# A change to a kernel

A Trainium2 kernel in Tile. Each change is traced through the code before it is run; then its result is given, and at the end why.

## The inputs

From the reference program:

~~~python
D_MODEL = 2048
BATCH = 1
SEQ = 256
DEPTH = 1
D_CONV = D_MODEL // 2
CONV_GROUPS = 16
CONV_WIDTH = 3
D_ATTN = D_MODEL - D_CONV
N_HEADS = 8
HEAD_DIM = D_ATTN // N_HEADS
D_MIX = D_CONV + D_ATTN
D_IN = 4 * D_CONV + 4 * D_ATTN
MOBA_BLOCK = 256
MOBA_TOPK = 3
Q_CHUNK = 64
EPS = 1e-6
CONV_WIDTH_2 = D_MODEL // 2
CONV_KERNEL = 31
SSM_WIDTH = D_MODEL // 2
SSM_GROUP = 16
SSM_GROUPS = SSM_WIDTH // SSM_GROUP
SSM_STATE = 64
N_BRANCHES = 2
IN_WIDTH = 2 * CONV_WIDTH_2 + SSM_WIDTH + N_BRANCHES * D_MODEL
PEER_HEADS = 8
PEER_KEYS = 128
PEER_EXPERTS = PEER_KEYS * PEER_KEYS
PEER_QDIM = 256
PEER_HALF = PEER_QDIM // 2
PEER_TOPK = 16
PEER_TOKEN_BLOCK = 128
RMS_EPS = 1e-6
LN_EPS = 1e-5
DT_MIN = 1e-3
DT_MAX = 1e-1
_drawn_inputs = setup_inputs
def setup_inputs(seed=0):
    out = dict(first_inputs(seed))
    for name, value in second_inputs(seed + 1).items():
        if name != "x":
            out[name + "_2"] = value
    return out
def setup_inputs(seed=0):
    import zlib
    import numpy as np
    out = dict(_drawn_inputs(seed))
    spreads = {}
    factors = {'norm_mix_2': 3.772,
     'b_gate_2': 26.162,
     'conv_b_dw_2': 13.373,
     'conv_ln_g_2': 13.105,
     'conv_ln_b_2': 24.348,
     'ssm_a_re_2': 64.0,
     'ssm_a_im_2': 19.653,
     'ssm_log_dt_2': 20.602,
     'ssm_b_re_2': 31.662,
     'ssm_b_im_2': 31.44,
     'ssm_c_re_2': 32.6,
     'ssm_c_im_2': 30.749,
     'norm_final_2': 20.167,
     'norm_ffn_2': 13.841}
    for name, (base, spread) in spreads.items():
        noise = np.random.default_rng([zlib.crc32(name.encode()), seed]).standard_normal(out[name].shape)
        drawn = base * np.exp(spread * noise) if base else spread * noise
        out[name] = __import__('jax').numpy.asarray(drawn.astype(out[name].dtype))
    for name, factor in factors.items():
        out[name] = (out[name] * factor).astype(out[name].dtype)
    return out
~~~

## The kernel

This version passes the check below. Parts that the changes do not touch are left out, as marked.

~~~python
from contextlib import ExitStack
import numpy as np
import concourse.bass as bass
import concourse.tile as tile
from concourse import mybir
from concourse._compat import with_exitstack
from concourse.masks import make_identity
F32 = mybir.dt.float32
F32R = mybir.dt.float32r
U32 = mybir.dt.uint32
I32 = mybir.dt.int32
AF = mybir.ActivationFunctionType
ALU = mybir.AluOpType
AX = mybir.AxisListType
P = 128
T = 256
D = 2048
KT = 16
NH = 8
EPS = 1e-6
LN_EPS = 1e-5
NEG = -1e30
GROUPS = [(0, 32), (32, 32), (64, 16), (80, 8), (88, 4)]
NS_ = 92
NT = T - NS_
TPS = 2048 // NT
def FV(ap):
    return ap.bitcast(F32)
PCOLS = [
    ("g1", 16), ("convw", 24), ("qg", 1), ("kg", 1), ("cog", 8), ("aog", 8),
    ("g2", 16), ("bgate", 32), ("cwdw", 248), ("cbdw", 8), ("lng", 8), ("lnb", 8),
    ("are", 32), ("aim", 32), ("ldt", 32), ("ssmd", 8), ("gffn", 16),
]
NPAR = sum(n for _, n in PCOLS)
class Weave:
    def __init__(self):
        self.gens = []
        self.free = []
        self.fine = []
        self.paced = []
        self.pace, self.paced_credit = 0.74 * 2350, 0
        self.credit = 0
        self.fine_credit = 0
    def add(self, gen, free=False):
        (self.free if free else self.gens).append(gen)
    def run(self, budget):
        for gen in list(self.free):
            cost = 0
            while cost is not None:
                try:
                    cost = next(gen)
# ... lines 52 to 54 left out
        self.credit = min(self.credit + budget, budget)
        for gen in list(self.gens):
            while self.credit > 0:
                try:
                    cost = next(gen)
# ... lines 60 to 65 left out
    def run_paced(self):
        for gen in list(self.paced):
            self.paced_credit = min(self.paced_credit + self.pace, self.pace)
            while self.paced_credit > 0:
                try:
                    cost = next(gen)
                except StopIteration:
                    self.paced.remove(gen)
                    break
                if cost is None:
                    break
                self.paced_credit -= cost
    def run_fine(self, budget):
        self.fine_credit = min(self.fine_credit + budget, budget)
        for gen in list(self.fine):
            while self.fine_credit > 0:
                try:
                    self.fine_credit -= next(gen)
                except StopIteration:
                    self.fine.remove(gen)
                    break
    def drain(self):
        while self.gens or self.free or self.fine:
            self.credit = 0
            self.run_fine(1e9)
            self.run(1e9)
        self.credit = 0
    def finish(self, gen):
        for _ in gen:
            pass
        for q in (self.gens, self.free, self.fine, self.paced):
            if gen in q:
                q.remove(gen)
@with_exitstack
def body(ctx, tc, xT, par, wst, kst, bblk, cblk, gfin, uexp, vexp, out):
    nc = tc.nc
    big = ctx.enter_context(tc.tile_pool(name="big", bufs=1))
    psp = ctx.enter_context(tc.tile_pool(name="psp", bufs=1, space=bass.MemoryType.PSUM))
    drp = ctx.enter_context(tc.tile_pool(name="drp", bufs=1, space=bass.MemoryType.DRAM))
    ctx.enter_context(tc.manual_schedule())
    S = {}
    def slots(ks, dt=F32):
        for k in ks:
            S[k] = big.tile([P, 1024 if k in (24, 25) else 2048], dt, tag=f"s{k}", name=f"s{k}")
        return [S[k] for k in ks]
    B = [psp.tile([P, 512], F32, name=f"b{i}") for i in range(8)]
    prm = big.tile([P, NPAR], F32, name="prm")
    ident = big.tile([P, P], F32, name="ident")
    onesm = big.tile([P, P], F32, name="onesm")
    mask = big.tile([P, P], F32, name="mask")
    small = big.tile([P, 128], F32, name="small")
# ... lines 117 to 120 left out
    RAW, HI, LO = slots(range(0, 3)), slots(range(3, 6), F32R), slots(range(6, 8), F32R)
    slots([24, 25])
    LDH, LDL = 2, 1
    WU = 192
# ... lines 125 to 127 left out
    n_v = [0]
    hi_of = lambda i: HI[i % len(HI)]
    lo_of = lambda i: LO[i % len(LO)]
    EARLY = []
    w_free, w_slot = [], {}
    def raw_of(i):
        return RAW[i % 3] if i < WU else EARLY[i - WU] if i < WU + 3 else S[w_slot[i]]
    def raw_free(i):
        if i < WU:
            return i - 3 < ws["lo"]
        if i < WU + 3:
            return bool(EARLY)
        if i < WU + 6:
            return i - 6 < ws["lo"]
        return bool(w_free)
    def w_release(i):
        k = w_slot.pop(i, None)
        if k is not None:
            w_free.append(k)
    def w_load():
        i = ws["dma"]
        if i >= WU + 3:
            w_slot[i] = i - WU - 3 if i < WU + 6 else w_free.pop(0)
        src, dst_view = order[i]
        nc.sync.dma_start(dst_view(raw_of(i)), src)
        ws["dma"] += 1
    def w_hi():
        i = ws["hi"]
        if i not in whole:
            nc.scalar.activation(hi_of(i), raw_of(i), AF.Copy)
        ws["hi"] += 1
    def w_lo():
        i = ws["lo"]
        if i not in whole:
            nc.vector.tensor_tensor(out=lo_of(i), in0=raw_of(i), in1=FV(hi_of(i)), op=ALU.subtract)
        ws["lo"] += 1
    def w_loads():
        while ws["dma"] < len(order) and raw_free(ws["dma"]):
            w_load()
    def w_ahead(i):
        last = len(order) - 1
        w_loads()
        while ws["lo"] <= min(i + LDL, last) and ws["dma"] > ws["lo"]:
            if ws["hi"] <= ws["lo"]:
                w_hi()
            w_lo()
            w_loads()
        while ws["hi"] <= min(i + LDH, last) and ws["dma"] > ws["hi"]:
            w_hi()
# ... lines 177 to 179 left out
    for kind, j in plan:
# ... lines 181 to 186 left out
    TMPS = S[24]
    NRING = 4
    free_units = [S[25][:, k * T:(k + 1) * T] for k in range(4)]
    free_pairs = []
    def tmp():
        k = tcur["n"]
        tcur["n"] = (k + 1) % NRING
        return TMPS[:, k * T:(k + 1) * T]
    def hold(n=1):
        return (free_units if n == 1 else free_pairs).pop(0)
    def drop(ap, n=1):
        (free_units if n == 1 else free_pairs).append(ap)
# ... lines 199 to 204 left out
        for _ in parts or ():
# ... lines 206 to 212 left out
    def flush():
        while pend:
            pend.pop(0)()
    def mm_k(ps, wh, wl, xs, ks, start, stop, woff=0):
        n = len(ks)
        for j, k in enumerate(ks):
            a, b = wh[:, woff + j * P:woff + (j + 1) * P], wl[:, woff + j * P:woff + (j + 1) * P]
            xh, xl = xs(k)
            nc.tensor.matmul(ps, a, xh, start=(start and j == 0), stop=False)
            nc.tensor.matmul(ps, a, xl, start=False, stop=False)
            nc.tensor.matmul(ps, b, xh, start=False, stop=(stop and j == n - 1))
    def mm_perm(ps, wh, wl, xs, perm):
        for j, k in enumerate(perm):
            a, b = wh[:, k * P:(k + 1) * P], wl[:, k * P:(k + 1) * P]
            xh, xl = xs(k)
            nc.tensor.matmul(ps, a, xh, start=(j == 0), stop=False)
            nc.tensor.matmul(ps, a, xl, start=False, stop=False)
            nc.tensor.matmul(ps, b, xh, start=False, stop=(j == len(perm) - 1))
            if j % 4 == 3:
                yield
    def mm_wide(ps, wh, wl, xs2, perm):
        if ps.shape[-1] == T:
            yield from mm_perm(ps, wh, wl, lambda k: (xs2(k)[:, :T], xs2(k)[:, T:]), perm)
            return
        for j, k in enumerate(perm):
            a, b = wh[:, k * P:(k + 1) * P], wl[:, k * P:(k + 1) * P]
            x2 = xs2(k)
            nc.tensor.matmul(ps, a, x2, start=(j == 0), stop=False)
            nc.tensor.matmul(ps[:, :T], b, x2[:, :T], start=False, stop=(j == len(perm) - 1))
            if j % 4 == 3:
                yield
    def total(ps, dst=None):
        if ps.shape[-1] == T:
            return ps
        t = tmp()
        nc.scalar.activation(t, ps[:, T:], AF.Copy)
        dst = t if dst is None else dst
        nc.vector.tensor_tensor(out=dst, in0=ps[:, :T], in1=t, op=ALU.add)
        return dst
    def copy_to(ps, dst):
        if ps.shape[-1] == T:
            nc.scalar.activation(dst, ps, AF.Copy)
        else:
            total(ps, dst)
        return dst
    def hl2(slots):
        def f(k):
            return slots[k // 4][:, (k % 4) * 512:(k % 4 + 1) * 512]
        return f
    def hl_view(slots):
        def f(k):
            s = slots[k // 4]
            o = (k % 4) * 512
            return s[:, o:o + T], s[:, o + T:o + 512]
        return f
    def t_view(slots):
        def f(k):
            return slots[k // 8][:, (k % 8) * T:(k % 8 + 1) * T]
        return f
    def split_to(src, xh, xl):
        nc.scalar.activation(xh, src, AF.Copy)
        nc.vector.tensor_tensor(out=xl, in0=src, in1=FV(xh), op=ALU.subtract)
# ... lines 275 to 291 left out
    rbuf = big.tile([P, T], F32, name="rbuf")
    NS = [B[6][:, 0:64], B[7][:, 0:64]]
    sqsum = big.tile([P, T], F32, name="sqsum")
    def sum_tokens(sq, start, stop):
        for tt in range(2):
            nc.tensor.matmul(NS[tt], sq[:, tt * P:(tt + 1) * P], onesm[:, 0:64], start=start, stop=stop)
    def need_sqrt():
        nc.scalar.activation(small[:, 127:128], eps_t, AF.Sqrt)
    def norm_hl(xv, gain, hv, scratch, fill=None):
        c = small[:, 96:106]
        m, s, r, u = c[:, 0:2], c[:, 2:4], c[:, 4:6], c[:, 6:8]
        V = nc.vector
# ... lines 304 to 309 left out
        V.tensor_tensor(out=u, in0=r, in1=r, op=ALU.mult)
        V.tensor_tensor(out=u, in0=u, in1=m, op=ALU.mult)
        V.tensor_scalar(u, u, -0.5, 1.5, op0=ALU.mult, op1=ALU.add)
        V.tensor_tensor(out=r, in0=r, in1=u, op=ALU.mult)
# ... lines 314 to 371 left out
    NB = B[7]
# ... lines 373 to 386 left out
    MB = [0]
    banks = [0, 1, 2]
    def mmbank():
        MB[0] = (MB[0] + 1) % len(banks)
        return B[banks[MB[0]]][:, :T]
    def mmbank2(wide=True):
        MB[0] = (MB[0] + 1) % len(banks)
        b = B[banks[MB[0]]]
        return b if wide else b[:, :T]
    AUX = [0]
    def aux():
        AUX[0] = (AUX[0] + 1) % 2
        return B[3 + AUX[0]]
# ... lines 400 to 402 left out
        def f():
            q = copy_to(ps, sl(q_s, j))
            sq = hold()
            nc.scalar.activation(sq, q, AF.Square)
            def g():
                yield None
                for tt in range(2):
                    nc.tensor.matmul(B[5 + tt][:, j * 64:(j + 1) * 64], sq[:, tt * P:(tt + 1) * P], onesm[:, 0:64],
                                     start=True, stop=True)
                drop(sq)
            weave.add(g(), True)
# ... lines 414 to 435 left out
        def f():
            vt = hold()
            copy_to(ps, vt)
            def g():
                yield None
                pv = NB[:, (j % 2) * T:(j % 2 + 1) * T]
                for tt in range(2):
                    nc.tensor.transpose(pv[:, tt * P:(tt + 1) * P], vt[:, tt * P:(tt + 1) * P], ident)
                drop(vt)
                yield None
                nc.scalar.activation(sl(v_s, j), pv, AF.Copy)
            weave.add(g(), True)
        return f
    ATN = B[6]
    def q_scale():
        yield None
        yield None
        t0 = small[:, 24:40]
        for tt in range(2):
            nc.scalar.activation(t0[:, tt * 8:tt * 8 + 8], B[5 + tt].rearrange("p (h c) -> p h c", h=8)[:, :, 0],
                                 AF.Sqrt, scale=1.0 / P, bias=eps_t)
        nc.vector.reciprocal(rq, t0)
        nc.vector.tensor_scalar(rq, rq, P ** -0.5, None, op0=ALU.mult)
# ... lines 459 to 461 left out
        for _ in range(g):
# ... lines 463 to 507 left out
    def ev_copy(ps, dst):
        def f():
            copy_to(ps, dst)
        return f
# ... lines 512 to 515 left out
            def g():
                w = [col["convw"][:, j * 3 + k:j * 3 + k + 1] for k in range(3)]
                t = tmp()
                nc.vector.tensor_scalar(t, u, w[2], None, op0=ALU.mult)
                nc.vector.scalar_tensor_tensor(
                    out=t[:, 1:], in0=u[:, :T - 1], scalar=w[1], in1=t[:, 1:], op0=ALU.mult, op1=ALU.add)
                nc.vector.scalar_tensor_tensor(
                    out=t[:, 2:], in0=u[:, :T - 2], scalar=w[0], in1=t[:, 2:], op0=ALU.mult, op1=ALU.add)
                nc.scalar.activation(u, t, AF.Copy)
                yield 1300
            weave.add(g(), True)
        return f
    SQB = B[6][:, T:512]
# ... lines 529 to 534 left out
            def g():
                yield None
                nc.tensor.matmul(SQB, onesm, sq, start=(j == 0), stop=(j == 7))
                drop(sq)
                if j == 7:
                    yield None
                    yield from rstd(SQB, 1.0 / 1024, EPS, rconv)
            weave.add(g(), True)
        return f
    rconv = big.tile([P, T], F32, name="rconv")
    def ev_z(ps, src, gain, r, j, k):
        def f():
            z = tmp()
            nc.scalar.activation(z, total(ps, z), AF.Silu)
            u = sl(src, j)
            nc.vector.scalar_tensor_tensor(
                out=u, in0=u, scalar=gain[:, j:j + 1], in1=r, op0=ALU.mult, op1=ALU.mult)
            nc.vector.tensor_tensor(out=u, in0=u, in1=z, op=ALU.mult)
            split_to(u, *yv(k))
        return f
    decay = big.tile([P, 32], F32, name="decay")
    pi2 = small[:, 63:64]
    cpr3 = [S[23][:, k * 1024:(k + 1) * 1024].rearrange("p (s c) -> p s c", s=32) for k in range(2)]
    tabd = drp.tile([32, P, 2, T], F32, name="tabd")
    nc.gpsimd.memset(pi2, float(np.pi / 2))
    def ssm_params():
        sp = S[15]
        cnt = [0]
        V = nc.vector
        def new(n=32):
            o = cnt[0]
            cnt[0] += n
            return sp[:, o:o + n]
        def ts(out, a, s1, op0, s2=None, op1=None):
            if op1 is None:
                V.tensor_scalar(out, a, s1, None, op0=op0)
            else:
                V.tensor_scalar(out, a, s1, s2, op0=op0, op1=op1)
        def tt(out, a, b, op):
            V.tensor_tensor(out=out, in0=a, in1=b, op=op)
        MAGIC = 12582912.0
        A, M_, SU = ALU.add, ALU.mult, ALU.subtract
# ... lines 577 to 618 left out
        lr, li, den, t, cr, ci = new(), new(), new(), new(), new(), new()
# ... lines 620 to 635 left out
        G = nc.gpsimd.tensor_tensor
# ... lines 637 to 692 left out
    for kind, j in plan[3:]:
# ... lines 694 to 734 left out
    xd = drp.tile([2, P, 2048], F32, name="xd")
# ... lines 736 to 740 left out
    def bload(ct):
        nc.scalar.dma_start(bexp[ct % 2], bblk[ct])
# ... lines 743 to 751 left out
    WB, YB, LB = B[2:6], B[6], B[7]
    ncre = S[25].rearrange("p (s c) -> p s c", s=32)
    def tload(s):
        nc.scalar.dma_start(tabs[s % 4].rearrange("p (c t) -> p c t", c=2), tabd[s])
    def ssm():
# ... lines 757 to 762 left out
        M_, A, SU = ALU.mult, ALU.add, ALU.subtract
# ... lines 764 to 891 left out
        while ssm_gen in weave.gens:
# ... lines 893 to 915 left out
    def ev_u(ps, j):
        def f():
            nc.scalar.activation(sl(uA, j), ps, AF.Copy)
            ssm_ready[0] += 1
        return f
    def ev_glu(ps, j):
        def f():
            s = tmp()
            nc.scalar.activation(s, ps, AF.Sigmoid)
            nc.vector.tensor_tensor(out=sl(glu, j), in0=sl(glu, j), in1=s, op=ALU.mult)
            conv_ready[0] += 1
        return f
    def ev_gate(ps, dst, j):
        def f():
            nc.scalar.activation(dst, ps, AF.Sigmoid, bias=col["bgate"][:, j:j + 1])
        return f
# ... lines 932 to 957 left out
    def ev_vg(pss, j):
        def f():
            s = tmp()
            nc.scalar.activation(s, pss[1], AF.Sigmoid)
            nc.vector.tensor_tensor(out=s, in0=pss[0], in1=s, op=ALU.mult)
            nc.vector.tensor_tensor(out=g1(j), in0=s, in1=g1(j), op=ALU.mult)
        return f
    def ev_co(pss, j):
        def f():
            for k in range(2):
                e = 2 * j + k
                nc.vector.tensor_tensor(out=g0(e), in0=pss[k], in1=g0(e), op=ALU.mult)
                nc.vector.tensor_tensor(out=g0(e), in0=g0(e), in1=g1(e), op=ALU.add)
                split_to(g0(e), *mv(e))
        return f
    def two(pss, xs):
        def f(wh, wl):
            for k in range(2):
                mm_k(pss[k], wh, wl, xs, range(8), True, True, woff=k * 1024)
        return f
    for j in range(KT):
# ... lines 979 to 985 left out
    for j in range(KT):
        ps = mmbank2(1 and j < KT - 1)
        residual_step(ps, j, xv, hl2(h_s), allk)
    flush()
    weave.drain()
    banks[:] = [0, 1, 2]
    p_s = slots(range(14, 18), F32R)
    pv, pv2 = hl_view(p_s), hl2(p_s)
    slots([11, 12, 13, 18, 19, 20, 21, 22, 23])
    xd2 = drp.tile([2, P, 2048], F32, name="xd2")
    xrow = drp.tile([NS_, D], F32, name="xrow")
    hrow = drp.tile([NS_, D], F32, name="hrow")
    sd = drp.tile([4, 64, D], F32, name="sd")
    lists = [drp.tile([P, 2, n], F32, name=f"li{n}") for _, n in GROUPS[2:]]
    NSP = 6
    STAY = [16, 16, 16, 16, 4]
    assert 16 * NSP + sum(STAY) == NT
    gd = drp.tile([16, P, NSP, 8, 16], F32, name="gd")
    for c in range(2):
        nc.gpsimd.dma_start(xd2[c], x_s[c])
    todo = list(range(4))
    def transpose(pb, view, dst, q):
        for d in range(4):
            nc.tensor.transpose(pb[:, d * P:(d + 1) * P], view(4 * q + d)[:, 0:P], ident)
        return lambda: nc.scalar.activation(dst[:, q * 512:(q + 1) * 512], pb, AF.Copy)
    def fill(part):
        for f in [transpose(b, xv, S[19], todo.pop(0)) for b in (B[3], B[4])]:
            f()
    n_s = [S[20], S[21]]
    norm_hl(xv, col["gffn"], pv, n_s, fill=fill)
    EARLY.extend(slots([8, 9, 10]))
    nc.gpsimd.dma_start(xrow, S[19][0:NS_, :])
    nv = t_view(n_s)
    scor = [S[22], S[23]]
# ... lines 1020 to 1023 left out
    def act_at(i):
        s = S[ring[i // TPS % len(ring)]]
        return s[:, i % TPS * NT:(i % TPS + 1) * NT]
    iota = big.tile([P, P], F32, name="iota")
    ones_i = scr[:, 0:P].bitcast(I32)
    nc.gpsimd.iota(ones_i, pattern=[[1, P]], base=0, channel_multiplier=0)
    nc.gpsimd.tensor_copy(iota, ones_i)
    def transposes():
        for q in range(4):
            f = transpose(B[6 + q % 2], nv, S[18], q)
            yield None
            f()
        nc.gpsimd.dma_start(hrow, S[18][0:NS_, :])
        rows(0)
# ... lines 1038 to 1040 left out
    def scores():
        for h in range(NH):
# ... lines 1043 to 1045 left out
            for tt in range(2):
                for c in range(2):
                    o = (tt * 2 + c) * P
                    nc.tensor.matmul(pb[:, o:o + P], q_ready[2 * h + c][:, tt * P:(tt + 1) * P],
                                     keys[:, (2 * h + c) * P:(2 * h + c + 1) * P], start=True, stop=True)
            yield None
            for tt in range(2):
                nc.scalar.activation(sl(scor[tt], h), pb[:, tt * T:(tt + 1) * T], AF.Copy)
            s_ready[0] += 1
    s_ready = [0]
    o_ = [0]
    def cut(n):
        o_[0] += n
        return scr[:, o_[0] - n:o_[0]]
    st = cut(256).rearrange("p (h c k) -> p h c k", h=8, c=2)
    ix = cut(256).bitcast(U32).rearrange("p (h c k) -> p h c k", h=8, c=2)
    ixf = cut(256).rearrange("p (h c k) -> p h c k", h=8, c=2)
    best = cut(128).rearrange("p (h k) -> p h k", h=8)
    pos = cut(128).bitcast(U32).rearrange("p (h k) -> p h k", h=8)
    ab = cut(256).rearrange("p (c h k) -> p c h k", c=2, h=8)
    abr = cut(256)
    abu = abr.bitcast(U32).rearrange("p (c h k) -> p c h k", c=2, h=8)
    gat = cut(128).rearrange("p (h k) -> p h k", h=8)
    idx = cut(256).rearrange("p (c h k) -> p c h k", c=2, h=8)
    gsum = cut(16)
    def top16(vals, inds, src, work):
        V = nc.vector
        return [
            lambda: V.max(out=vals[:, 0:8], in_=src),
            lambda: V.max_index(out=inds[:, 0:8], in_max=vals[:, 0:8], in_values=src),
            lambda: V.match_replace(out=work, in_to_replace=vals[:, 0:8], in_values=src, imm_value=-3.0e38),
            lambda: V.max(out=vals[:, 8:16], in_=work),
            lambda: V.max_index(out=inds[:, 8:16], in_max=vals[:, 8:16], in_values=work)]
    flat = lambda ap: ap.rearrange("p h k -> p (h k)")
    LCOL = [0, 64, 128, 160, 176]
    ids = mask.bitcast(U32)
    by_part = lambda ap, hs: ap.rearrange("p (q h j) -> p h q j", q=4, h=8)[:, hs]
    parts4 = lambda ap: ap.rearrange("p h (q j) -> p h q j", q=4)
    def number(h):
        hs = slice(h, h + 4)
        nc.vector.scalar_tensor_tensor(out=ab[:, 0, hs], in0=idx[:, 0, hs], scalar=float(P), in1=idx[:, 1, hs],
                                       op0=ALU.mult, op1=ALU.add)
        nc.vector.tensor_copy(by_part(ids, hs), parts4(ab[:, 0, hs]))
    def hand_to(c, g, k0=0, k1=None):
        t0, n = GROUPS[g]
        Q = P // n
        K = P // Q
        k1 = K if k1 is None else k1
        src = abr[:, P:2 * P] if c else ids
        dst = rbuf[:, LCOL[g] + c * K:LCOL[g] + c * K + K]
        dst = dst if c else dst.bitcast(U32)
        if g < 2:
            for q in range(Q):
                nc.gpsimd.dma_start(dst[n * q:n * q + n, k0:k1], src[t0:t0 + n, K * q + k0:K * q + k1])
            return
        li = lists[g - 2][:] if c else lists[g - 2].bitcast(U32)
        nc.gpsimd.dma_start(li.rearrange("(q t) c k -> t c q k", t=n)[:, c],
                            src[t0:t0 + n, :].rearrange("p (q k) -> p q k", q=Q))
        nc.gpsimd.dma_start(dst, li[:, c])
    told = set()
    def picks(tt, h):
        V = nc.vector
        hs = slice(h, h + 4)
        V.tensor_copy(ixf[:, hs], ix[:, hs])
        V.tensor_scalar(abu[:, 0, hs], pos[:, hs], 4, None, op0=ALU.logical_shift_right)
        V.tensor_scalar(abu[:, 1, hs], pos[:, hs], 15, None, op0=ALU.bitwise_and)
        V.tensor_copy(ab[:, :, hs], abu[:, :, hs])
        yield 900
        o4 = scor[tt].rearrange("p (h a b) -> p h a b", h=8, a=16)
        for c in range(2):
            for q in range(4):
                V.tensor_tensor(out=o4[:, h + q], in0=ab[:, c, h + q, :, None].to_broadcast([P, 16, 16]),
                                in1=iota[:, None, 0:16].to_broadcast([P, 16, 16]), op=ALU.is_equal)
            for q in range(4):
                V.tensor_tensor(out=o4[:, h + q], in0=o4[:, h + q],
                                in1=ixf[:, h + q, c, None, :].to_broadcast([P, 16, 16]), op=ALU.mult)
            V.tensor_reduce(out=idx[:, c, hs, :], in_=o4[:, hs], axis=AX.X, op=ALU.add)
            yield 3900
    def topk():
        V = nc.vector
        for tt in range(2):
            for h in range(NH + 1):
                while h < NH and s_ready[0] <= h:
                    yield None
                chains = []
                if h < NH:
                    w2 = tmp()
                    for c in range(2):
                        src = scor[tt][:, h * T + c * P:h * T + (c + 1) * P]
                        chains.append(top16(st[:, h, c, :], ix[:, h, c, :], src, w2[:, c * P:(c + 1) * P]))
                if h > 0:
# ... lines 1137 to 1166 left out
            if tt == 0:
                V.tensor_copy(by_part(abr[:, P:2 * P], slice(0, 8)), parts4(gat))
                for g in range(len(GROUPS)):
                    hand_to(1, g)
                told.add("gates")
            yield None
            pb = B[5]
            for n, src in enumerate((gat, idx[:, 0], idx[:, 1])):
                nc.tensor.transpose(pb[:, n * P:(n + 1) * P], flat(src), ident)
            yield None
            for n, dst in enumerate((gT, i1T, i2T)):
                nc.scalar.activation(dst[:, tt * P:(tt + 1) * P], pb[:, n * P:(n + 1) * P], AF.Copy)
            nc.scalar.activation(ngT[:, tt * P:(tt + 1) * P], pb[:, 0:P], AF.Copy, scale=-1.0)
            yield None
        weave.fine.append(gb_gen)
    stg = [S[23], S[11]]
    kept = []
    GB = [B[6], B[7]]
    oh = [[S[22][:, (8 * n + k) * P:(8 * n + k + 1) * P] for k in range(8)] for n in range(2)]
    pend_g = []
    def stage(n):
        return stg[n % 2] if n < NSP else kept[n - NSP]
    def by_expert(n):
        return stage(n).rearrange("p (i t) -> p i t", i=P)
    def gbuild():
        retired.update([13, 18])
        free_b[:] = [b for b in free_b if b not in retired]
        kept.extend(slots([9]) + [stg[0], None, None, S[24][:, 0:4 * P]])
        for t4 in range(NT // 4):
            pb = GB[t4 % 2]
            t = NS_ + t4 * 4
            if t4 == 4 * (NSP + 2):
                while retired & set(flying):
                    next(sp_gen)
                kept[2:4] = slots([18, 13])
            nc.vector.tensor_tensor(
                out=S[22][:, (t % 8) * P:(t % 8 + 4) * P].rearrange("p (t j) -> p t j", t=4),
                in0=iota[:, None, :].to_broadcast([P, 4, P]),
                in1=i2T[:, t:t + 4, None].to_broadcast([P, 4, P]), op=ALU.is_equal)
            for q in range(4):
                o, tq = oh[1][(t + q) % 8], slice(t + q, t + q + 1)
                if q < 2:
                    nc.scalar.activation(o, iota, AF.Abs, scale=-1.0, bias=i1T[:, tq])
                    nc.scalar.activation(o, o, AF.Relu, scale=ngT[:, tq], bias=gT[:, tq])
                else:
                    nc.vector.tensor_scalar(o, iota, i1T[:, tq], gT[:, tq], op0=ALU.is_equal, op1=ALU.mult)
            yield 1350
            pend_g.append((t4, pb))
            if len(pend_g) > 1:
                gmm(*pend_g.pop(0))
            if t4 == 4 * NSP + 5:
                gload(0, nc.scalar)
                gload(1, nc.scalar)
        while pend_g:
            gmm(*pend_g.pop(0))
            yield 500
    def gmm(t4, pb):
        n = t4 // 4
        sg = by_expert(n).rearrange("p i t -> p t i")
        for q in range(4):
            t = NS_ + t4 * 4 + q
            nc.tensor.matmul(pb[:, q * P:(q + 1) * P], oh[0][t % 8], oh[1][t % 8], start=True, stop=True)
        nc.scalar.activation(sg[:, (t4 % 4) * 4:(t4 % 4) * 4 + 4, :],
                             pb.rearrange("p (t i) -> p t i", t=4), AF.Copy)
        if t4 % 4 == 3 and n < NSP:
            nc.scalar.dma_start(gd[:, :, n].rearrange("b p i t -> p b i t"),
                                by_expert(n).rearrange("p (b i) t -> p b i t", b=16))
    gblk = lambda b: S[11][:, b % 2 * 1024:b % 2 * 1024 + NSP * P].rearrange("p (n i t) -> p n i t", n=NSP, i=8)
    def gload(b, eng):
        eng.dma_start(gblk(b), gd[b])
    def weigh(i):
        a = act_at(i)
        a3 = a[:, 0:16 * NSP].rearrange("p (n t) -> p n t", n=NSP)
        nc.vector.tensor_tensor(out=a3, in0=a3, in1=gblk(i // 8)[:, :, i % 8, :], op=ALU.mult)
        t0 = 16 * NSP
        for n, w in enumerate(STAY):
            r = a[:, t0:t0 + w]
            nc.vector.tensor_tensor(out=r, in0=r, in1=by_expert(NSP + n)[:, i, :], op=ALU.mult)
            t0 += w
        if i % 8 == 7 and i // 8 + 2 < 16:
            gload(i // 8 + 2, nc.gpsimd)
    x_rep, gaddr = S[19], rbuf.bitcast(U32)
    AHEAD = 4
    dots = sqsum
    batches = [(g, k) for g, (_, n) in enumerate(GROUPS) for k in range(0, n, 4)]
    items = []
    for j in range(len(batches) + 1):
        pair = [("u", j), ("v", j - 1)]
        if 0 < j < len(batches) - 1 and batches[j][0] != batches[j - 1][0]:
            pair.reverse()
        for kind, m in pair:
            if 0 <= m < len(batches):
                items += [(kind, batches[m][0], batches[m][1] + k) for k in range(4)]
    free_b, flying, retired = [], [], set()
    DCOL = [0, 32, 64, 80, 88]
    n_gathered = [0]
    def gathers():
        while free_b and n_gathered[0] < len(items):
            kind, g, k = items[n_gathered[0]]
            if "all" not in told and not ("first" in told and g == 0 and k < 16):
                return
            b = free_b.pop(0)
            nc.gpsimd.indirect_dma_start(
                out=S[b][:], out_offset=None, in_=uexp if kind == "u" else vexp,
                in_offset=bass.IndirectOffsetOnAxis(ap=gaddr[:, LCOL[g] + k:LCOL[g] + k + 1], axis=0))
            flying.append(b)
            n_gathered[0] += 1
    def rows(g):
        t0, n = GROUPS[g]
        for q in range(P // n):
            nc.gpsimd.dma_start(x_rep[n * q:n * q + n, :], hrow[t0:t0 + n, :])
    def sp_start():
        assert ws["n"] == WU
        slots([6, 5, 7, 18, 3, 4])
        free_b.extend([6, 5, 7, 18])
        w_free.extend([3, 4])
        gathers()
        weave.paced.append(sp_gen)
    def sparse():
        V = nc.vector
        more = [12, 13]
        for _ in range(AHEAD):
            gathers()
            yield None
        V.memset(sel, 0.0)
        for g, (t0, n) in list(enumerate(GROUPS))[2:]:
            V.tensor_reduce(out=sel[:, NS_ * (g - 2) + t0:NS_ * (g - 2) + t0 + n],
                            in_=ident.rearrange("p (q t) -> p t q", t=n), axis=AX.X, op=ALU.add)
        late, sums = [], []
        acc_s = None
        for m, (kind, g, k) in enumerate(items):
            t0, n = GROUPS[g]
            while n_gathered[0] <= m or (kind == "v" and "gates" not in told):
                gathers()
                yield None
            b = flying.pop(0)
            buf = S[b]
            dots_, acts = [dots[:, o + DCOL[g]:o + DCOL[g] + n] for o in (0, P)]
            if kind == "u":
                V.tensor_tensor_reduce(out=buf, in0=buf, in1=x_rep, scale=1.0, scalar=0.0,
                                       op0=ALU.mult, op1=ALU.add, accum_out=dots_[:, k:k + 1])
                if k % 4 == 3:
                    late.append((m + 2, acts[:, k - 3:k + 1], dots_[:, k - 3:k + 1]))
            else:
                a = acts[:, k:k + 1]
                if k % 4 == 0:
                    a4, o = acts[:, k:k + 4], LCOL[g] + n + k
                    V.tensor_tensor(out=a4, in0=a4, in1=rbuf[:, o:o + 4], op=ALU.mult)
                if g == 0 and k == 0:
                    acc_s = slots([10])[0]
                if g == len(GROUPS) - 1 and k == 0:
                    acc_s = slots([19])[0]
                if k == 0:
                    V.tensor_scalar(acc_s, buf, a, None, op0=ALU.mult)
                else:
                    V.scalar_tensor_tensor(out=acc_s, in0=buf, scalar=a, in1=acc_s, op0=ALU.mult, op1=ALU.add)
            while late and m >= late[0][0]:
                _, dst, src = late.pop(0)
                nc.scalar.activation(dst, src, AF.Gelu_apprx_tanh)
            if b not in retired:
                free_b.append(b)
            if more and s_ready[0] == NH:
                slots(more)
                free_b.extend(more)
                more = []
            gathers()
            if kind == "u" and k == n - 1 and g < len(GROUPS) - 1:
                rows(g + 1)
            if kind == "v" and k == n - 1:
                if g < 2:
                    for q in range(4):
                        nc.gpsimd.dma_start(sd[q, t0:t0 + n, :], acc_s[n * q:n * q + n, :])
                else:
                    sums.append((m + (6 if g == 2 else 3), g, acc_s))
            if kind == "v" and k == n - 1 and g == 2:
                while n_v[0] <= 7 * TPS:
                    yield None
                y_rows.append(slots([15])[0][0:NS_, :])
                nc.gpsimd.dma_start(y_rows[0], xrow)
            if sums and m == sums[0][0]:
                yield 2350
                yield from join_rows(*sums.pop(0)[1:])
            yield 2350
        y = y_rows[0]
        gb = [S[b] for b in (5, 6, 7, 12)]
        quarters = [gb[q][0:64, :] for q in range(4)]
        for q in range(4):
            nc.gpsimd.dma_start(quarters[q], sd[q])
        for _ in range(3):
            yield None
        yield from join_rows(*sums.pop(0)[1:])
        for q in range(4):
            V.tensor_tensor(out=y[0:64, :], in0=y[0:64, :], in1=quarters[q], op=ALU.add)
            yield 800
        while not gf_there[0]:
            yield None
        c = small[0:NS_, 40:50]
        nc.scalar.activation(gb[0][0:NS_, :], y, AF.Square, accum_out=c[:, 0:1])
        V.tensor_tensor(out=y, in0=y, in1=gf[0:NS_, :], op=ALU.mult)
        yield 2350
        rstd_col(c[:, 0:1], c)
        yield None
        nc.scalar.activation(y, y, AF.Copy, scale=c[:, 3:4])
        nc.gpsimd.dma_start(out[0:NS_, :], y)
    sel, u_done = prm[:, 0:3 * NS_], [False]
    y_rows = []
    def join_rows(g, acc_s):
        t0, n = GROUPS[g]
        while not u_done[0]:
            yield None
        s_ = sel[:, NS_ * (g - 2):NS_ * (g - 1)]
        for h in range(2):
            for c in range(2):
                nc.tensor.matmul(B[c][0:NS_, :], s_, acc_s[:, (2 * h + c) * 512:(2 * h + c + 1) * 512],
                                 start=True, stop=True)
            yield None
            for c in range(2):
                r = y_rows[0][64:NS_, (2 * h + c) * 512:(2 * h + c + 1) * 512]
                nc.vector.tensor_tensor(out=r, in0=r, in1=B[c][64:NS_, :], op=ALU.add)
            yield 1400
    def rstd_col(ssq, c):
        V = nc.vector
        m, s, r, u = [c[:, n:n + 1] for n in range(1, 5)]
        m, r, s, u = m, u, s, r
        V.tensor_scalar(m, ssq, 1.0 / D, EPS, op0=ALU.mult, op1=ALU.add)
        nc.scalar.activation(s, m, AF.Sqrt)
        V.reciprocal(r, s)
        V.tensor_tensor(out=u, in0=r, in1=r, op=ALU.mult)
        V.tensor_tensor(out=u, in0=u, in1=m, op=ALU.mult)
        V.tensor_scalar(u, u, -0.5, 1.5, op0=ALU.mult, op1=ALU.add)
        V.tensor_tensor(out=u, in0=r, in1=u, op=ALU.mult)
    gf_there = [False]
    sc_gen, tk_gen, gb_gen, sp_gen = scores(), topk(), gbuild(), sparse()
    weave.add(sc_gen, True)
    weave.add(tk_gen)
    NU0, NV1 = 58, 70
    steps = [("u", i) for i in range(NU0)]
    for i in range(P):
        steps.append(("v", i))
        for u in range(NU0 + i * (P - NU0) // NV1, NU0 + (i + 1) * (P - NU0) // NV1):
            if u < P:
                steps.append(("u", u))
    assert sorted(steps) == sorted((k, i) for k in "uv" for i in range(P))
    for n, (kind, i) in enumerate(steps):
        order.append((wst[WU + i] if kind == "u" else vexp[i * P:(i + 1) * P, :], plain))
    whole.update(range(WU, WU + 2 * P))
    qbuf = [S[12][:, k * T:(k + 1) * T] for k in range(4)]
    def ev_pq(ps, j):
        def f():
            q_ready[j] = qbuf[j % 4]
            copy_to(ps, q_ready[j])
        return f
    TOP = 3000.0
# ... lines 1420 to 1429 left out
    def u_step(i, budget, fine=0.0):
        ps = B[i % 2][:, :NT]
        def mm(raw):
            for k in range(KT):
                nc.tensor.matmul(ps, raw[:, k * P:(k + 1) * P], nv(k)[:, NS_:T], start=(k == 0), stop=(k == KT - 1))
                if k % 4 == 3:
                    yield
        step(mm, lambda: nc.scalar.activation(act_at(i), ps, AF.Gelu_apprx_tanh), budget, fine)
    acc = [B[2 + d // 3][:, (d % 3) * NT:(d % 3 + 1) * NT] for d in range(KT)]
    def open_sums():
        z = slots([22], F32R)[0][:, 0:512]
        nc.gpsimd.memset(FV(z), 0.0)
        for b in range(6):
            w = NT * min(3, KT - 3 * b)
            nc.tensor.matmul(B[2 + b][:, 0:w], z[:, 0:P], z[:, 0:w], start=True, stop=False)
    def v_products(i, raw, ds):
        for d in ds:
            nc.tensor.matmul(acc[d], raw[:, d * P:(d + 1) * P], act_at(i), start=False,
                             stop=(i == P - 1 and (d % 3 == 2 or d == KT - 1)))
    def v_step(i, budget):
        def mm(raw):
            for d in range(0, KT, 4):
                v_products(i, raw, range(d, d + 4))
                yield
        step(mm, lambda: None, budget)
        n_v[0] += 1
    for i in range(NU0):
        if i == 1:
            weave.finish(tr_gen)
        if i == 4 * TPS:
            slots([8])
        u_step(i, 3300.0, 4200.0 / 4)
# ... lines 1462 to 1464 left out
    slots([22])
    free_b.append(22)
    LAST = 2
    n_weighed = 0
    for kind, i in steps[NU0:-LAST]:
        if kind == "u":
            u_step(i, 0.0)
            if i == P - 1:
                flush()
                u_done[0] = True
                xq = slots([20, 21])
                nc.gpsimd.dma_start(xq[0][:, 0:8 * NT].rearrange("p (d t) -> p d t", d=8),
                                    xd2[0].rearrange("p (d t) -> p d t", d=8)[:, :, NS_:T])
                nc.gpsimd.dma_start(xq[0][:, 8 * NT:9 * NT], xd2[1][:, NS_:T])
                nc.gpsimd.dma_start(xq[1][:, 0:7 * NT].rearrange("p (d t) -> p d t", d=7),
                                    xd2[1].rearrange("p (d t) -> p d t", d=8)[:, 1:8, NS_:T])
            continue
        while n_weighed <= min(i + 2, P - 1):
            weigh(n_weighed)
            n_weighed += 1
        if i == P - 14:
            gf = slots([16])[0]
            nc.gpsimd.dma_start(gf, gfin.to_broadcast([P, D]))
        if i == P - 12:
            need_sqrt()
            gf_there[0] = True
        v_step(i, 0.0)
    while n_weighed < P:
        weigh(n_weighed)
        n_weighed += 1
    weave.finish(sp_gen)
    flush()
    n0 = ws["n"]
    w_ahead(n0 + LAST - 1)
    ws["n"] += LAST
    zs = slots([9, 23])
    rows_o = slots([10, 17])
    junk = slots([12])[0]
    TB = [B[0], B[1]]
    toks = [(0, P), (P, NT)]
    cols_ = [small[:, 60 + 10 * n:70 + 10 * n] for n in range(2)]
    sq = [small[:, 80 + 10 * n:80 + 10 * n + 6] for n in range(2)]
    jobs = []
    def join(b):
        ds = range(3 * b, min(3 * b + 3, KT))
        z = zs[b // 3][:, (b % 3) * 3 * NT:((b % 3) * 3 + len(ds)) * NT]
        w = len(ds) * NT
        x0 = xq[b // 3][:, (b % 3) * 3 * NT:(b % 3) * 3 * NT + w]
        nc.vector.tensor_tensor(out=z, in0=B[2 + b][:, 0:w], in1=x0, op=ALU.add)
        return ds, z
    def turn(b, ds, z):
        for n, (t0, t1) in enumerate(toks):
            pt = TB[n][0:t1 - t0, 0:len(ds) * P]
            for j in range(len(ds)):
                nc.tensor.transpose(pt[:, j * P:(j + 1) * P], z[:, j * NT + t0:j * NT + t1], ident)
            r = slice(3 * b * P, 3 * b * P + len(ds) * P)
            nc.scalar.activation(junk[0:t1 - t0, r], pt, AF.Square, accum_out=sq[n][0:t1 - t0, b:b + 1])
            nc.vector.tensor_tensor(out=rows_o[n][0:t1 - t0, r], in0=pt, in1=gf[0:t1 - t0, r], op=ALU.mult)
    prev = None
    for b in range(6):
        for i in range(LAST):
            v_products(P - LAST + i, raw_of(n0 + i), range(3 * b, min(3 * b + 3, KT)))
        if prev is not None:
            turn(*prev)
        prev = (b, *join(b))
    turn(*prev)
    for n, (t0, t1) in enumerate(toks):
# ... lines 1532 to 1535 left out
        dst = out[NS_ + t0:NS_ + t1, :]
# ... lines 1537 to 1540 left out
def wtiles(w):
    k, e = w.shape
    return w.reshape(k // P, P, e // P, P).transpose(2, 1, 0, 3).reshape(e // P, P, k)
def cols(v):
    return v.reshape(-1, P).T
# ... lines 1546 to 1583 left out
_INS = ["xT", "par", "wst", "kst", "bblk", "cblk", "gfin", "uexp", "vexp"]
def kernel(**inputs):
# ... lines 1586 to 1590 left out
    for name in _INS:
        a = np.ascontiguousarray(laid[name])
        arrays[f"in_{name}_dram"] = a
        args.append(nc.dram_tensor(f"in_{name}_dram", a.shape, mybir.dt.from_np(a.dtype), kind="ExternalInput").ap())
    args.append(nc.dram_tensor("out_0_dram", (T, D), F32, kind="ExternalOutput").ap())
# ... lines 1596 to 1600 left out
~~~

## The check

Each version is built for the chip and then run in the instruction-level simulator with its race detector on. The run must end, and the outputs must be finite and agree with the reference within bounds. A version can fail by a data race, a semaphore race, a deadlock, NaN or inf, wrong values, a read of memory that it has not written, or a refusal by the build. The simulator fills memory that was never written with NaN and refuses most reads of bytes that still belong to an earlier tile. Tile gives a tile its slot at its first write; tiles of one tag take their slots in the order in which the code first writes them, while other ready work may be reordered; a deadlock over slots is found when the kernel is built. The race detector takes semaphore waits and drains, with what follows from them, as order. Queue order serves between TensorE's matmuls and transposes, except in the row-tile case below; on another engine it does not order a compute instruction's write after an earlier compute instruction's read, whatever the distance. It also counts as data races, when nothing orders them, two engines on one PSUM bank and 32-partition quadrant, reads included; two matmuls from different row tiles of one tiling mode into one bank and quadrant; and two Pool instructions in which different Q7 cores both read or both write the same 16 partitions, the cores being counted from each operand's start partition. A wait on an engine's compute instruction covers its earlier compute instructions. Most reads of SBUF or PSUM bytes last written under another tensor's name are refused, padding included.

## Change 1, to the kernel above

~~~diff
--- before.py
+++ after.py
@@ -20,8 +20,8 @@
 EPS = 1e-6
 LN_EPS = 1e-5
 NEG = -1e30
-GROUPS = [(0, 32), (32, 32), (64, 16), (80, 8), (88, 4)]
-NS_ = 92
+GROUPS = [(0, 32), (32, 32), (64, 32)]
+NS_ = 96
 NT = T - NS_
 TPS = 2048 // NT
 def FV(ap):
@@ -38,7 +38,7 @@
         self.free = []
         self.fine = []
         self.paced = []
-        self.pace, self.paced_credit = 0.74 * 2350, 0
+        self.pace, self.paced_credit = 0.76 * 2350, 0
         self.credit = 0
         self.fine_credit = 0
     def add(self, gen, free=False):
@@ -995,10 +995,9 @@
     xd2 = drp.tile([2, P, 2048], F32, name="xd2")
     xrow = drp.tile([NS_, D], F32, name="xrow")
     hrow = drp.tile([NS_, D], F32, name="hrow")
-    sd = drp.tile([4, 64, D], F32, name="sd")
-    lists = [drp.tile([P, 2, n], F32, name=f"li{n}") for _, n in GROUPS[2:]]
+    ysum = drp.tile([64, D], F32, name="ysum")
     NSP = 6
-    STAY = [16, 16, 16, 16, 4]
+    STAY = [16, 16, 16, 16]
     assert 16 * NSP + sum(STAY) == NT
     gd = drp.tile([16, P, NSP, 8, 16], F32, name="gd")
     for c in range(2):
@@ -1077,7 +1076,7 @@
             lambda: V.max(out=vals[:, 8:16], in_=work),
             lambda: V.max_index(out=inds[:, 8:16], in_max=vals[:, 8:16], in_values=work)]
     flat = lambda ap: ap.rearrange("p h k -> p (h k)")
-    LCOL = [0, 64, 128, 160, 176]
+    LCOL = [0, 64, 128]
     ids = mask.bitcast(U32)
     by_part = lambda ap, hs: ap.rearrange("p (q h j) -> p h q j", q=4, h=8)[:, hs]
     parts4 = lambda ap: ap.rearrange("p h (q j) -> p h q j", q=4)
@@ -1094,14 +1093,8 @@
         src = abr[:, P:2 * P] if c else ids
         dst = rbuf[:, LCOL[g] + c * K:LCOL[g] + c * K + K]
         dst = dst if c else dst.bitcast(U32)
-        if g < 2:
-            for q in range(Q):
-                nc.gpsimd.dma_start(dst[n * q:n * q + n, k0:k1], src[t0:t0 + n, K * q + k0:K * q + k1])
-            return
-        li = lists[g - 2][:] if c else lists[g - 2].bitcast(U32)
-        nc.gpsimd.dma_start(li.rearrange("(q t) c k -> t c q k", t=n)[:, c],
-                            src[t0:t0 + n, :].rearrange("p (q k) -> p q k", q=Q))
-        nc.gpsimd.dma_start(dst, li[:, c])
+        for q in range(Q):
+            nc.gpsimd.dma_start(dst[n * q:n * q + n, k0:k1], src[t0:t0 + n, K * q + k0:K * q + k1])
     told = set()
     def picks(tt, h):
         V = nc.vector
@@ -1191,7 +1184,7 @@
     def gbuild():
         retired.update([13, 18])
         free_b[:] = [b for b in free_b if b not in retired]
-        kept.extend(slots([9]) + [stg[0], None, None, S[24][:, 0:4 * P]])
+        kept.extend(slots([9]) + [stg[0], None, None])
         for t4 in range(NT // 4):
             pb = GB[t4 % 2]
             t = NS_ + t4 * 4
@@ -1258,7 +1251,7 @@
             if 0 <= m < len(batches):
                 items += [(kind, batches[m][0], batches[m][1] + k) for k in range(4)]
     free_b, flying, retired = [], [], set()
-    DCOL = [0, 32, 64, 80, 88]
+    DCOL = [0, 32, 64]
     n_gathered = [0]
     def gathers():
         while free_b and n_gathered[0] < len(items):
@@ -1289,9 +1282,7 @@
             gathers()
             yield None
         V.memset(sel, 0.0)
-        for g, (t0, n) in list(enumerate(GROUPS))[2:]:
-            V.tensor_reduce(out=sel[:, NS_ * (g - 2) + t0:NS_ * (g - 2) + t0 + n],
-                            in_=ident.rearrange("p (q t) -> p t q", t=n), axis=AX.X, op=ALU.add)
+        V.tensor_reduce(out=sel[:, 64:96], in_=ident.rearrange("p (q t) -> p t q", t=32), axis=AX.X, op=ALU.add)
         late, sums = [], []
         acc_s = None
         for m, (kind, g, k) in enumerate(items):
@@ -1314,8 +1305,6 @@
                     V.tensor_tensor(out=a4, in0=a4, in1=rbuf[:, o:o + 4], op=ALU.mult)
                 if g == 0 and k == 0:
                     acc_s = slots([10])[0]
-                if g == len(GROUPS) - 1 and k == 0:
-                    acc_s = slots([19])[0]
                 if k == 0:
                     V.tensor_scalar(acc_s, buf, a, None, op0=ALU.mult)
                 else:
@@ -1333,57 +1322,47 @@
             if kind == "u" and k == n - 1 and g < len(GROUPS) - 1:
                 rows(g + 1)
             if kind == "v" and k == n - 1:
-                if g < 2:
-                    for q in range(4):
-                        nc.gpsimd.dma_start(sd[q, t0:t0 + n, :], acc_s[n * q:n * q + n, :])
-                else:
-                    sums.append((m + (6 if g == 2 else 3), g, acc_s))
-            if kind == "v" and k == n - 1 and g == 2:
-                while n_v[0] <= 7 * TPS:
-                    yield None
-                y_rows.append(slots([15])[0][0:NS_, :])
-                nc.gpsimd.dma_start(y_rows[0], xrow)
-            if sums and m == sums[0][0]:
-                yield 2350
-                yield from join_rows(*sums.pop(0)[1:])
+                sums.append((m + 2, g))
+            if sums and m == sums[0][0] and g < 3:
+                chunks.extend((sums[0][1], c, acc_s) for c in range(4))
+                sums.pop(0)
+            if kind == "u" and g == 2 and k == n - 1:
+                y, z = slots([15, 16])
+                nc.gpsimd.dma_start(y[0:NS_, :], xrow)
+                nc.gpsimd.dma_start(z[0:64, :], ysum)
             yield 2350
-        y = y_rows[0]
-        gb = [S[b] for b in (5, 6, 7, 12)]
-        quarters = [gb[q][0:64, :] for q in range(4)]
-        for q in range(4):
-            nc.gpsimd.dma_start(quarters[q], sd[q])
-        for _ in range(3):
-            yield None
-        yield from join_rows(*sums.pop(0)[1:])
-        for q in range(4):
-            V.tensor_tensor(out=y[0:64, :], in0=y[0:64, :], in1=quarters[q], op=ALU.add)
-            yield 800
+        y, z = y[0:NS_, :], z[0:NS_, :]
+        V.tensor_tensor(out=y[0:64, :], in0=y[0:64, :], in1=z[0:64, :], op=ALU.add)
+        yield 1000
+        while not u_done[0]:
+            yield None
+        for c in range(4):
+            nc.tensor.matmul(B[c % 2][0:NS_, :], sel, acc_s[:, c * 512:(c + 1) * 512], start=True, stop=True)
+            r = y[64:NS_, c * 512:(c + 1) * 512]
+            V.tensor_tensor(out=r, in0=r, in1=B[c % 2][64:NS_, :], op=ALU.add)
+            if c % 2:
+                yield 1000
         while not gf_there[0]:
             yield None
         c = small[0:NS_, 40:50]
-        nc.scalar.activation(gb[0][0:NS_, :], y, AF.Square, accum_out=c[:, 0:1])
+        nc.scalar.activation(z, y, AF.Square, accum_out=c[:, 0:1])
         V.tensor_tensor(out=y, in0=y, in1=gf[0:NS_, :], op=ALU.mult)
         yield 2350
         rstd_col(c[:, 0:1], c)
         yield None
         nc.scalar.activation(y, y, AF.Copy, scale=c[:, 3:4])
         nc.gpsimd.dma_start(out[0:NS_, :], y)
-    sel, u_done = prm[:, 0:3 * NS_], [False]
-    y_rows = []
-    def join_rows(g, acc_s):
-        t0, n = GROUPS[g]
-        while not u_done[0]:
-            yield None
-        s_ = sel[:, NS_ * (g - 2):NS_ * (g - 1)]
-        for h in range(2):
-            for c in range(2):
-                nc.tensor.matmul(B[c][0:NS_, :], s_, acc_s[:, (2 * h + c) * 512:(2 * h + c + 1) * 512],
-                                 start=True, stop=True)
-            yield None
-            for c in range(2):
-                r = y_rows[0][64:NS_, (2 * h + c) * 512:(2 * h + c + 1) * 512]
-                nc.vector.tensor_tensor(out=r, in0=r, in1=B[c][64:NS_, :], op=ALU.add)
-            yield 1400
+    sel, u_done = prm[:, 0:NS_], [False]
+    chunks = []
+    def join_chunk(b):
+        if not chunks:
+            return
+        g, c, acc_s = chunks.pop(0)
+        r = slice(c * 512, (c + 1) * 512)
+        nc.tensor.matmul(b[0:32, :], sel[:, 64:96], acc_s[:, r], start=True, stop=True)
+        nc.scalar.activation(acc_s[0:32, r], b[0:32, :], AF.Copy)
+        if c == 3:
+            nc.scalar.dma_start(ysum[32 * g:32 * g + 32, :], acc_s[0:32, :])
     def rstd_col(ssq, c):
         V = nc.vector
         m, s, r, u = [c[:, n:n + 1] for n in range(1, 5)]
@@ -1489,6 +1468,7 @@
             need_sqrt()
             gf_there[0] = True
         v_step(i, 0.0)
+        join_chunk(B[(NU0 + i + 1) % 2])
     while n_weighed < P:
         weigh(n_weighed)
         n_weighed += 1
~~~

### Trace

1. The diff, hunk by hunk.
 - `GROUPS` becomes three groups of 32. `NS_` is 96, `NT` is 160, and `TPS` is 2048 // 160 = 12.
 - `pace` goes from 0.74 to 0.76 of 2350.
 - DRAM tiles `sd` and `lists` go; `ysum` [64, D] comes. `STAY` loses its last 4.
 - `LCOL` is [0, 64, 128]. `hand_to` keeps only the direct DMAs.
 - `kept` loses the S[24] entry. `DCOL` is [0, 32, 64].
 - `sel` shrinks to 96 columns of `prm`, with one reduce into columns 64:96.
 - The accumulator is slot 10 throughout; the slot 19 accumulator goes.
 - At the end of a group, `chunks` is filled. At the last "u" of group 2, `y, z = slots([15, 16])`, loaded from `xrow` and `ysum`.
 - The tail adds `z`, does four matmuls on B[0]/B[1], and squares into `z`.
 - `join_rows` is replaced by `join_chunk(b)`, called after each `v_step` with B[(NU0+i+1)%2].

2. Do the counts fit? `16 * NSP + sum(STAY)` = 96 + 64 = 160 = NT, so the assert holds. `gbuild` makes 40 trips, so n reaches 9 and `kept[3]` is the last entry used. At t4 = 32, `kept[2:4]` receives slots 18 and 13, and n = 8 is first evacuated at t4 = 32 or later. t % 8 alternates 0 and 4, since 96 is a multiple of 8. Counts agree.

3. Does `hand_to` stay inside its buffers? For g = 2, t0 = 64, n = 32, Q = 4 and K = 32. The id columns are 128:160 and the gate columns 160:192 of `rbuf`, which has 256. Source rows 64:96 belong to the first 128 tokens. The layout `(q h j)` with q = 4 matches `K * q`. The callers for c = 0 are in left-out lines of `topk`, but groups 0 and 1 already use this form.

4. Is the new `sel` right? `ident.rearrange("p (q t) -> p t q", t=32)` summed over q gives 1 where p % 32 == t. Columns 0:64 are zero from the memset, so the tail matmul puts group 2's sums in output rows 64:96. `join_chunk` uses `sel[:, 64:96]`, 32 columns, and puts its sums in rows 0:32. Operands are F32 in SBUF and each output is one bank of 512 columns. The tail add has output, SBUF input and PSUM input all starting at partition 64.

5. Does `join_chunk` hit a bank still in use? After v_i it takes B[(59+i)%2]. The u step following v_i is u_{58+i}, on the other bank. The previous one, u_{57+i}, used the same bank, and v_i's step came between. In the first 58 u steps, two banks serve consecutive steps, so an evacuation has to be issued by the time the bank comes round again. `step` is partly left out, so the exact point is not shown. Accumulators sit in B[2] to B[7], so their open sums are untouched: as the Trainium skill's PSUM page states, a `first_mm` clears only its own bank and quadrants.

6. Can group 1 overwrite `acc_s` before group 0's chunks leave it? Items number 192. Group 0's last v is m = 63. The pair reversal at j = 8 puts u8 and u9 after it, so group 1's first v is m = 72. Chunks are filled at m = 65. Seven items at 0.76 per pass take 9 or 10 passes of `run_paced`. Taking one pass per step, alternating v and u steps give at least four `join_chunk` calls, one per chunk. For group 1, m = 127, 129 and 136 give the same gap. It just suffices. Group 2's entry in `sums` waits for m = 193, which never comes, and the tail handles that group.

7. Who else holds slots 15 and 16? `slots` calls `big.tile(..., tag=f"s{k}")` from a pool with `bufs=1`, so `z` and any other tile of tag s16 share one slot. The unchanged main loop has `if i == P - 14: gf = slots([16])[0]` followed by `nc.gpsimd.dma_start(gf, gfin...)`. The diff does not touch that line. Is `gf` therefore a second tile on the slot of `z`, with overlapping life?

8. The lives, from the code. `gf` is written at i = 114. It is read by `V.tensor_tensor(out=y, in0=y, in1=gf[0:NS_, :], ...)` in `sparse`, and again in every `turn` after `weave.finish(sp_gen)`. `z` is first written by `nc.gpsimd.dma_start(z[0:64, :], ysum)` at the item with kind "u", g = 2, k = 31. It is read by the `y + z` add after the item loop, and written by the Square activation. That activation comes after `while not gf_there[0]`, so after i = 116. The two lives overlap in either order of creation.

9. Which is written first? u23 begins at m = 132 + 6·8 = 180, so k = 31 is m = 183, the 184th item. At 1786 credit per pass against 2350 per item, it comes near pass 241. Four `None` yields from `AHEAD` add four passes. Step v114 is step 58 + 140 + 45 = 243, and `gf` is created before it. The forced `next(sp_gen)` calls in `gbuild` can win back a few items, so the numeric margin is small. `gf` first is the likely order.

10. With `gf` first: the DMA into `z` needs the slot that `gf` holds. `gf` is released only after all its accessors, including `y * gf` and the later `turn` multiplies. `y * gf` reads the `y` that `y + z` wrote, and that add needs the DMA into `z`. So the DMA waits for the release of `gf`, the release waits for `y * gf`, and `y * gf` waits for the DMA. No reordering breaks this; the loop is made of data and slot dependences alone.

11. With `z` first: the `gf` DMA waits for the last accessor of `z`, the Square. That Square follows the last gathers, while the `gf` DMA sits on the Pool queue at i = 114. Gathers not yet issued at that point sit behind it on the same queue. At m = 183, only about five buffers (5, 6, 7, 12, 22) are in rotation, so items up to about 188 have been asked for and 189 to 191 come later. With queue order kept, this order also closes a loop unless those gathers were issued before i = 114.

12. Remaining places, briefly. `y` in slot 15 lost the guard `while n_v[0] <= 7 * TPS`, but m = 183 falls late, near i = 114 or beyond, past 84 v steps. `ysum` is written by two scalar-queue DMAs and read once; both are Tile tiles, so that pair is tracked. `rows_o = slots([10, 17])` comes after `finish(sp_gen)`, when `acc_s` is done.

13. Weighing. The narrow chunk timing and the bank choice close or depend on unseen lines of `step`. The double claim on tag s16, by `z` and the untouched `gf`, does not close: in the likely order its wait cycle is independent of scheduling. The forecast is a slot deadlock found at build.

Verdict before the run: it deadlocks (chance of passing: 5 in 100).

### Result

The version deadlocked.

~~~text
DeadlockException: Deadlock detected!
Tile s16_17730 (needed by I-17732, InstDMACopy from kernel.py::1332) is waiting for a slot of tag 's16' (without tag= or offset=, a tile's tag is its name) of pool 'big' (bufs=1); all of that tag's slots are held by s16_17653.
If the tiles on a line above must be live at the same time, raise bufs= for their tag or give some of them another tag.
  line 1576, in kernel: with tile.TileContext(nc) as tc:
~~~

## Trying a fix

Steps 7 to 10 found it: `s16_17730`, needed by the copy I-17732, is `z` loading `ysum`, and holder `s16_17653` is `gf`. One repair is another slot. Slot 19 suits: `x_rep` has its last reader at m = 183, just before `z` is made.

~~~diff
--- before.py
+++ after.py
@@ -1328,5 +1328,5 @@
                 sums.pop(0)
             if kind == "u" and g == 2 and k == n - 1:
-                y, z = slots([15, 16])
+                y, z = slots([15, 19])
                 nc.gpsimd.dma_start(y[0:NS_, :], xrow)
                 nc.gpsimd.dma_start(z[0:64, :], ysum)
~~~

Every read of `x_rep` and every `rows` load is issued before `z` takes tag s19, and no later printed line claims that tag. `gf` then keeps slot 16 to the end, so the cycle is gone. What remains could have been hidden: the four chunks must leave `acc_s` before m = 72 and 136, the shared banks depend on `step`, and slot 15 has lost its guard. By the trace's counts these hold, so a pass is likely. Chance of passing: 80 in 100.

The patched version passed the check.

The run confirms that with `z` in slot 19 the build orders and the outputs agree; the patched version was not run on a chip. The patch cures the fault and keeps the change. The forecast's bank and chunk timing leaned on left-out lines of `step`. Loading `ysum` after the item loop into slot 5, as the old quarters were, is another place to mend; it was not run.

## Why change 1 failed

A tag with `bufs=1`, as every tag of `big` is here, holds one live tile, and the next tile on it waits at its first write for every access to the holder, reads and writes alike. The rule comes from `big` and from `slots`, which names its tag by number alone. Before the change `gf` shared slot 16 with no tile of the tail: the quarters lay in slots 5, 6, 7 and 12, and the squares in slot 5.

On a chip. The build stops while the instructions are being ordered, so no program exists and nothing reaches a chip.

The trace in hindsight. Steps 7, 8 and 10 decided it: the two claims on one tag, the overlapping lives and the closed wait. Step 9's order, "`gf` first", was an estimate leaning on unseen lines of `topk` and `step`; the message, in which the load of `z` is what waits, agrees with it.

Steps 5 and 6 also rested on the left-out `step`. The patched version keeps that bank choice and chunk timing and passed, which supports both without showing the margin. Step 11's branch was not run and not needed.

To carry over. When a change takes a new tile through `slots` on a `bufs=1` tag, look up every other `slots` call with that number, unchanged lines included. Check that no access to the first tile depends on the second tile's first write.
